# A change to a kernel

A Trainium2 kernel in raw Bass. Each change is traced through the code before it is run; then its result is given, and at the end why.

## The inputs

From the reference program:

~~~python
D_MODEL = 1024
BATCH = 1
SEQ = 256
DEPTH = 2
ATTN_HEADS = 8
ATTN_HEAD_DIM = 64
ATTN_WIDTH = ATTN_HEADS * ATTN_HEAD_DIM
IDX_HEADS = 4
IDX_HEAD_DIM = 64
MAX_TOPK = 256
Q_BLOCK = 128
HGRN_HEADS = 4
HGRN_KEY_DIM = 128
HGRN_VAL_DIM = 128
HGRN_F_WIDTH = HGRN_HEADS * HGRN_KEY_DIM
HGRN_WIDTH = HGRN_HEADS * HGRN_VAL_DIM
HGRN_CHUNK = 64
D_FF = -(-8 * D_MODEL // (3 * 256)) * 256
ROPE_THETA = 10000.0
EPS = 1e-6
IN_WIDTHS = (ATTN_WIDTH, ATTN_WIDTH, ATTN_WIDTH,
             IDX_HEADS * IDX_HEAD_DIM, IDX_HEAD_DIM, IDX_HEADS,
             HGRN_F_WIDTH, HGRN_F_WIDTH, HGRN_WIDTH, HGRN_WIDTH,
             D_MODEL, D_MODEL)
D_IN = sum(IN_WIDTHS)
DEPTH_2 = 1
D_MIX = D_MODEL
ATTN_WIDTH_2 = D_MIX // 2
HEAD_DIM = 64
N_HEADS = ATTN_WIDTH_2 // HEAD_DIM
CONV_WIDTH = D_MIX - ATTN_WIDTH_2
CONV_GROUPS = CONV_WIDTH // HEAD_DIM
CONV_K = 31
D_IN_2 = 3 * ATTN_WIDTH_2 + N_HEADS + 2 * CONV_WIDTH
D_FF_2 = int(math.ceil((8 * D_MODEL / 3) / 256) * 256)
def setup_inputs(seed=0):
    out = dict(first_inputs(seed))
    for name, value in second_inputs(seed + 1).items():
        if name != "x":
            out[name + "_2"] = value
    return out
def setup_inputs(seed=0):
    import zlib
    import numpy as np
    out = dict(_drawn_inputs(seed))
    spreads = {}
    factors = {'norm_mix': 4.07,
     'norm_ffn': 4.4,
     'q_norm': 8.0,
     'k_norm': 8.0,
     'hgrn_norm': 8.0,
     'hgrn_lower_bound': 6.234,
     'conv_b_2': 64.0,
     'conv_ln_g_2': 37.312,
     'conv_ln_b_2': 200.0,
     'mix_pre_g_2': 13.019,
     'mix_post_g_2': 34.224,
     'ffn_pre_g_2': 27.312,
     'ffn_post_g_2': 36.6,
     'ada_b_2': 4.0}
    for name, (base, spread) in spreads.items():
        noise = np.random.default_rng([zlib.crc32(name.encode()), seed]).standard_normal(out[name].shape)
        drawn = base * np.exp(spread * noise) if base else spread * noise
        out[name] = __import__('jax').numpy.asarray(drawn.astype(out[name].dtype))
    for name, factor in factors.items():
        out[name] = (out[name] * factor).astype(out[name].dtype)
    return out
~~~

## The kernel

This version passes the check below. Parts that the changes do not touch are left out, as marked.

~~~python
import math
from contextlib import ExitStack
import numpy as np
import concourse.bass as bass
from concourse import mybir
F32 = mybir.dt.float32
F32R = mybir.dt.float32r
I32 = mybir.dt.int32
U8 = mybir.dt.uint8
ALU = mybir.AluOpType
ACT = mybir.ActivationFunctionType
AX = mybir.AxisListType.X
P = 128
D = 1024
T = 256
NT = T // P
KC = D // P
DH = 64
H = 8
IH = 4
TOPK = 64
RH = 4
# ... lines 23 to 25 left out
CONV_K = 31
SCALE = DH ** -0.5
# ... lines 28 to 34 left out
UC = 256
# ... lines 36 to 77 left out
UNITS = plan_units()
U0 = {b: min(n for n, u in enumerate(UNITS) if u[1] == b) for b in range(3)}
UOUT = {b: min(n for n, u in enumerate(UNITS) if u[0] in ("out", "tout") and u[1] == b) for b in range(3)}
# ... lines 81 to 96 left out
NTH_NORM = {1: 0, 3: 1, 4: 2, 5: 3}
# ... lines 98 to 109 left out
    count, bank, last, out, free_at = {"act": 0, "dve": 0, "gu": 0}, 0, {}, [], []
# ... lines 111 to 134 left out
BANKS, MOD_FREE = plan_banks()
def build(nc, a, out):
    base = (nc.sbuf_base + 31) // 32 * 32
    def at(name, shape, dt, off_kb):
        return nc.alloc_sbuf_tensor_at(name, shape, dt, offset=base + int(off_kb * 1024))[:]
# ... lines 140 to 142 left out
    xT = at("xT", [P, KC, T], F32, 96)
    hh = at("h_hi", [P, KC, T], F32R, 104)
    hl = at("h_lo", [P, KC, T], F32R, 112)
    hn = at("h_norm", [P, KC, T], F32, 120)
    rel = at("rel", [P, IH, T], F32, 120)
    ytm = at("y_tm", [P, NT, 512], F32, 120)
    scr = at("scratch", [P, RH, T], F32, 124)
# ... lines 150 to 183 left out
    prT = at("probsT", [P, H, NT, P], F32, 167)
# ... lines 185 to 187 left out
    ya_h = at("ya_hi", [P, 4, T], F32R, 175)
    ya_l = at("ya_lo", [P, 4, T], F32R, 179)
# ... lines 190 to 208 left out
    cv = at("conv_acc", [P, 4, T], F32, 188)
    diag = [at(f"conv_diagonal{j}", [P, P], F32, (194, 155, 148, 124)[j // 8] + 0.5 * (j % 8)) for j in range(CONV_K)]
    yc_h = at("conv_out_hi", [P, 4, T], F32R, 148)
    yc_l = at("conv_out_lo", [P, 4, T], F32R, 155)
    sgate = at("conv_gate", [P, 2, T], F32, 192)
    lfa = at("f_abs", [8, T], F32, 152)
# ... lines 215 to 221 stand in the diff
    gain_diag = at("gain_diagonal", [P, KC, P], F32, 160)
    top = [base + 199 * 1024]
    def small(name, shape, dt=F32):
        t = nc.alloc_sbuf_tensor_at(name, shape, dt, offset=top[0])[:]
# ... lines 226 to 231 left out
    ones = small("ones", [P, P])
# ... lines 233 to 243 left out
    den = small("row_sum", [P, NT, H])
    cact = small("c_act", [P, KC])
    mod = small("mod", [P, 6, KC])
    gain = small("gain2", [P, 4, KC])
# ... lines 248 to 252 left out
    ident = con[:, 0:P]
# ... lines 254 to 259 left out
    S = [nc.alloc_psum_tensor(f"stream{i}", [P, 512], F32)[:] for i in range(4)]
    A = [nc.alloc_psum_tensor(f"steps{i}", [P, 512], F32)[:] for i in range(4)]
    sem = nc.alloc_semaphore
    class Event:
        def __init__(self, name, n=1):
            self.sem, self.n, self.seen = sem(name), n, 0
        def at(self, b, i=0):
            return self.sem, b * self.n + i + 1
        def upto(self, b):
            return self.sem, (b + 1) * self.n
# ... lines 270 to 272 left out
        def step(self):
            self.count += 1
            self.last = (self.sem, self.count)
            return self.sem, 1
        def mark(self, event):
            event.seen += 1
            self.last = (event.sem, event.seen)
            return event.sem, 1
    landed = [sem(f"raw_landed{i}") for i in range(RAW)]
    ada_landed = [sem(f"ada_landed{i}") for i in range(2)]
    split_hi, split_lo, unit_done = sem("split_hi"), sem("split_lo"), sem("unit_done")
# ... lines 284 to 286 left out
    evac = {"act": sem("evac_by_act"), "dve": sem("evac_by_dve")}
# ... lines 288 to 291 left out
    n_sq, n_ms, n_rs, n_hn, n_hi, n_lo = (Event(n, k) for n, k in (
# ... lines 293 to 301 left out
    x_turned, x_set, o_sq2, o_rs2 = Event("x_turned", 4), Event("x_tm_set", 4), Event("out_squares", 4), Event("out_rstd", 2)
# ... lines 303 to 306 left out
    evac["mod"] = ada_read.sem
# ... lines 308 to 314 left out
    a_lg, a_mx, a_ex, a_pt, a_pte, a_pv, a_y, a_yt, a_hi, a_lo = (Event(n, k) for n, k in (
        ("logits", 8), ("row_max_set", 2), ("probs_set", 2), ("probs_transposed", 6), ("probsT_set", 6),
        ("attended", 2), ("y_scaled", 2), ("y_transposed", 2), ("ya_hi_set", 2), ("ya_lo_set", 2)))
    r_k, r_m, r_lv, r_o, r_sq, r_var, r_rs, r_y, r_hi, r_lo, r_free, r_copy = (
        Event(n, k) for n, k in (
# ... lines 320 to 322 left out
    k_long, k_pack = Event("keys_decayed", 6), Event("keys_packed", 7)
    flip_set = Event("reversed_ident_set")
    r_back, r_back_set = Event("values_turned_back"), Event("values_reversed")
    r_diag, m_half = Event("diagonals_taken", 2), Event("merge_half", 2)
# ... lines 327 to 339 stand in the diff
        return UNITS[m][2]
    def unit(b, name):
        return next(m for m, u in enumerate(UNITS) if u[1] == b and u[2] == name and u[0] in ("tm", "tw", "fm"))
    def ncols(m):
# ... lines 344 to 346 left out
    def bank(m, i=0):
        return S[BANKS[m][0][i]]
    def evacuated(m):
        return evac[evac_engine(UNITS[m])], BANKS[m][2]
    HEAD_ORDER = (0, 2, 1, 3, 4, 6, 5, 7)
    conv_bank = bank(UOUT[2] + 3)
    turn_bank = [bank(UOUT[2] + j) for j in range(3)]
    row_bank = [turn_bank[1:3], [turn_bank[2], conv_bank]]
    sum_x, rest_x, rs_x = den[:, 0, 4:8], den[:, 1, 2:4], mx[:, 0, 0:2]
    def logit_bank(B, h):
        c = (h // 2) % 2
        return B[h % 2 + 2 * (h // 4)][:, T * c:T * c + T]
    def level_bank(i):
        return A[LEVEL_BANK[i]].rearrange("p (c q) -> p c q", c=RH)
# ... lines 361 to 367 left out
    def load_ada(sp, i):
        b, j = i // ADA_LAYER, i % ADA_LAYER
        if j == 0:
            sp.wait_ge(unit_done, UOUT[b])
# ... lines 372 to 376 left out
    def load(sp, m):
# ... lines 378 to 381 left out
        if kind == "merge":
            half = slot.rearrange("p (k n) -> p k n", n=UC)
            sp.dma_start(half[:, 0:4, :], block_cols(a["w_proj_attn"], b, c, w)).then_inc(done, 16)
            sp.dma_start(half[:, 4:8, :], block_cols(a["w_proj_hgrn"], b, c, w)).then_inc(done, 16)
# ... lines 386 to 419 left out
    def _(pe):
# ... lines 421 to 455 left out
        def stream(count, before=None, between=None):
            for _ in range(count):
# ... lines 458 to 467 left out
                for e, c in BANKS[m][1]:
                    pe.wait_ge(evac[e], c)
# ... lines 470 to 488 left out
                elif kind == "tw":
                    k0 = 0 if first_half(UNITS[m]) else 4
                    for t, k in in_order(NT, 4):
# ... lines 492 to 495 left out
                        pe.matmul(dst, h_l[:, k0 + k, ts], hi[:, k, :], start=False, stop=False)
                        mm = pe.matmul(dst, h_h[:, k0 + k, ts], lo[:, k, :], start=False, stop=k0 + k == KC - 1)
                elif kind == "merge":
                    for half in range(2):
                        mm = merge_half(m, half)
                elif kind == "down" and b == 2:
                    pe.wait_ge(*f_lo.at(b, name))
# ... lines 503 to 509 stand in the diff
                    g_h, g_l = gu_h[name % 2], gu_l[name % 2]
                    pe.wait_ge(*f_lo.at(b, name))
                    for n in range(KC):
                        for k in range(2):
                            ws = (slice(None), k, slice(P * n, P * n + P))
                            mm = three(A[n // 2][:, T * (n % 2):T * (n % 2) + T], hi[ws], lo[ws], g_h[:, k, :],
# ... lines 516 to 531 left out
        def half_unit(n):
            m = cur[0]
            if n == 0:
                pe.wait_ge(*lo_at(m))
                for e, c in BANKS[m][1]:
                    pe.wait_ge(evac[e], c)
# ... lines 538 to 545 left out
        def modulation(b, g):
            if g == 0:
                pe.wait_ge(*ones_rounded.at(b))
                pe.wait_ge(evac[MOD_FREE[b][0]], MOD_FREE[b][1])
# ... lines 550 to 567 left out
        def normed(ni, pairs=range(4)):
            return {2 * j: [n_lo.at(NTH_NORM[ni], j)] for j in pairs}
# ... lines 570 to 578 left out
        def attend(b, qt, free):
            n_s = P * (qt + 1)
            qs = slice(P * qt, P * qt + P)
            B = A
            for x in free:
                pe.wait_ge(*x)
            for n, h in enumerate(HEAD_ORDER):
                if (b, qt, n) == (2, 1, 4):
                    yield
                    pe.wait_ge(*a_lo.at(2, 0))
# ... lines 589 to 596 left out
            yield
            pe.wait_ge(*a_ex.at(b, qt))
            n_t = 0
            for h in range(H):
                for s in range(qt + 1):
                    mm = pe.transpose(B[n_t // 4][:, P * (n_t % 4):P * (n_t % 4) + P], pr[:, h, P * s:P * s + P], ident)
                    n_t += 1
# ... lines 604 to 609 stand in the diff
                    pe.wait_ge(*a_pte.at(b, (0, 2)[qt] + h // (4 // (qt + 1))))
                for s in range(qt + 1):
                    mm = pe.matmul(pv[:, DH * h:DH * h + DH], prT[:, h, s, :], v[:, s, DH * h:DH * h + DH],
                                   start=s == 0, stop=s == qt)
            mm.then_inc(a_pv.sem, 1)
            yield
# ... lines 616 to 621 left out
        def last_chunk():
            for e, c in BANKS[UOUT[2] + 3][1]:
                pe.wait_ge(evac[e], c)
# ... lines 625 to 632 left out
            yield
        def gain_rows(i):
            pe.wait_ge(*g_diag.at(i))
            if i == 0:
                pe.wait_ge(*x_set.at(0, 2))
            for c in range(KC):
                mm = pe.matmul(row_bank[i][c // 4][:, P * (c % 4):P * (c % 4) + P], ones, gain_diag[:, c, :], start=True, stop=True)
# ... lines 640 to 652 stand in the diff
            pe.wait_ge(*x_norm.at(0, half))
            pe.wait_ge(*x_scaled.at(0, half))
            for k in range(4 * half, 4 * half + 4):
                for t in range(NT):
                    mm = pe.transpose(A[k // 2][:, T * (k % 2) + P * t:T * (k % 2) + P * t + P],
                                      xn[:, 2 * t + half, P * (k % 4):P * (k % 4) + P], ident)
                if k % 2:
                    mm.then_inc(h_turned.sem, 1)
        def high_parts_first():
# ... lines 662 to 664 left out
            for e, c in BANKS[m][1]:
                pe.wait_ge(evac[e], c)
            hi = wh[m % SPL].rearrange("p (k n) -> p k n", k=KC)
            lo = wl[m % SPL].rearrange("p (k n) -> p k n", k=KC)
            for j in range(4):
                pairs = [(n, k) for n in range(2) for k in (2 * j, 2 * j + 1)]
                pe.wait_ge(*n_hi.at(NTH_NORM[5], j))
# ... lines 672 to 675 left out
                pe.wait_ge(*n_lo.at(NTH_NORM[5], j))
# ... lines 677 to 680 left out
        def feed_forward(b):
            if b == 2:
# ... lines 683 to 686 left out
                pe.wait_ge(*g_set.upto(1))
# ... lines 688 to 692 left out
            pe.wait_ge(*n_rs.at(2 * b + 1))
# ... lines 694 to 719 left out
        def mixer(b):
# ... lines 721 to 767 left out
            second = attend(b, 1, [a_lo.at(b, 0)])
# ... lines 769 to 778 left out
            pe.wait_ge(*a_lo.at(b, 1))
# ... lines 780 to 783 left out
            for i in range(8):
# ... lines 785 to 788 left out
                if i == 2 or i == 6:
                    pe.wait_ge(*(r_diag.upto(b) if i == 2 else r_free.at(b, 2)))
# ... lines 791 to 803 left out
                if i == 1:
                    pe.wait_ge(*r_diag.upto(b))
                    pe.wait_ge(*evacuated(unit(b, "hi1")))
                    pe.wait_ge(*flip_set.at(b))
                    pe.matmul(A[0][:, :], flip, v[:, 1, :], start=True, stop=True).then_inc(r_back.sem, 1)
            stream(1)
            pe.wait_ge(*r_free.upto(b))
            pe.wait_ge(*r_copy.upto(b))
# ... lines 812 to 825 left out
            stream(1, {2 * j: [g_lo.at(b, j)] for j in range(4)})
            stream(3)
            feed_forward(b)
        pe.wait_ge(*ones_set.at(0))
        mixer(0)
        mixer(1)
        pe.wait_ge(*sh_lo.at(0))
# ... lines 833 to 840 stand in the diff
        next(first)
        stream(1)
        next(first)
        stream(1)
        next(second)
        pe.wait_ge(*evacuated(unit(2, "v1")))
        next(first)
        next(taps)
        next(first)
        next(taps)
        next(second)
# ... lines 852 to 869 stand in the diff
        gain_rows(0)
        stream(2)
        gain_rows(1)
        feed_forward(2)
    @block.scalar
    def _(act):
        lane = Lane("act_lane")
# ... lines 877 to 881 left out
        def f(out_, in_, func, **kw):
            return act.activation(out_, in_, func, **kw)
        def split(m):
# ... lines 885 to 890 left out
            f(wh[m % SPL][:, 0:n], raw[m % RAW][:, 0:n], ACT.Copy).then_inc(split_hi, 1)
        def step():
            cur[0] += 1
        def split_ahead():
            split(cur[0] - 1 + SPL)
# ... lines 896 to 908 left out
        def rstd(dst, src, n, ev_in, ev_out, load=True):
# ... lines 910 to 912 left out
            f(dst, src, ACT.Ln, scale=1.0 / n, bias=eps[0:dst.shape[0], :]).then_inc(*lane.step())
            act.wait_ge(*lane.last)
            f(dst, dst, ACT.Exp, scale=-0.5).then_inc(*lane.mark(ev_out))
        def shift_hi(i):
            f(xs_h[:, :, T:T + 2], mod[:, 3 * i, :].unsqueeze(2).broadcast_to([P, KC, 2]), ACT.Copy).then_inc(*lane.mark(sh_hi))
# ... lines 918 to 927 left out
        def square(ni, j):
            f(hn[:, 2 * j:2 * j + 2, :], xT[:, 2 * j:2 * j + 2, :], ACT.Square).then_inc(*lane.mark(n_sq))
        def normed_hi(ni):
            for j in range(4):
                act.wait_ge(*n_hn.at(NTH_NORM[ni], j))
                if ni < 4:
                    f(hh[:, 2 * j:2 * j + 2, :], hn[:, 2 * j:2 * j + 2, :], ACT.Copy).then_inc(*lane.mark(n_hi))
                else:
                    for k in (2 * j, 2 * j + 1):
                        ins = f(hh[:, k, :], hn[:, k, :], ACT.Identity, bias=mod[:, 3 * (ni - 4), k:k + 1])
                        ins.then_inc(*(lane.mark(n_hi) if k % 2 else lane.step()))
        def diagonal_gains(i):
            for c in range(KC):
                ins = f(gain_diag[:, c, :], ident, ACT.Copy, scale=gain[:, 2 + i, c:c + 1])
                ins.then_inc(*(lane.mark(g_diag) if c == KC - 1 else lane.step()))
        def rows_in(i):
            for n in range(2):
                act.wait_ge(*g_row.at(i, n))
# ... lines 946 to 952 stand in the diff
            act.wait_ge(*lane.last)
            f(dst[:, t:t + 1], sums[:, 2 * t + 1:2 * t + 2], ACT.Ln, scale=1.0 / D, bias=rest[:, t:t + 1]).then_inc(*lane.step())
            act.wait_ge(*lane.last)
# ... lines 956 to 968 stand in the diff
            out_squares(1, p_part.at(0, 1))
            out_factor(0)
            out_squares(2, p_part.at(0, 2))
            x_squares(0)
            out_squares(3, (unit_done, UOUT[2] + 4))
# ... lines 974 to 977 left out
            f(rs_x, rest_x, ACT.Ln, scale=1.0 / D, bias=eps).then_inc(*lane.step())
            act.wait_ge(*lane.last)
            f(rs_x, rs_x, ACT.Exp, scale=-0.5).then_inc(*lane.mark(x_rs))
            act.wait_ge(*lane.last)
            for j in (2, 3):
                f(xn[:, j, :], x_tm[:, j, :], ACT.Copy, scale=rs_x[:, 1:2]).then_inc(*lane.mark(x_scaled))
            for j in range(4):
# ... lines 985 to 996 stand in the diff
            for j in range(4):
                out_squares(j, d_part.at(2, j) if j < 3 else (unit_done, len(UNITS)))
                if j % 2:
                    out_factor(j // 2)
        def attend(b, qt):
            n_s = P * (qt + 1)
            B = A
            act.wait_ge(*a_mx.at(b, qt))
            for h in range(H):
                scale = qsc[:, H * qt + h:H * qt + h + 1] if b < 2 else SCALE
                ins = f(pr[:, h, 0:n_s], pr[:, h, 0:n_s], ACT.Exp, scale=scale, bias=mx[:, qt, h:h + 1],
                        accum_out=den[:, qt, h:h + 1])
# ... lines 1009 to 1012 left out
            yield
            n_b = 2 * (qt + 1)
            for i in range(n_b):
                act.wait_ge(*a_pt.at(b, (0, 2)[qt] + i))
                if qt == 0:
                    dst = prT[:, 4 * i:4 * i + 4, 0, :]
                else:
# ... lines 1020 to 1025 stand in the diff
            yield
        def feed_forward(b):
            if b < 2:
                f(ones_r, ones, ACT.Copy).then_inc(*lane.mark(ones_rounded))
            for i in range(FS):
# ... lines 1031 to 1047 left out
                f(gu_h[i % 2].rearrange("p c t -> p (c t)"), gu, ACT.Copy).then_inc(f_hi.sem, 1)
                lane.last = f_hi.at(b, i)
                if b < 2 and i - 1 in ADA_STEPS:
                    for j in ADA_GROUPS[ADA_STEPS.index(i - 1)]:
# ... lines 1052 to 1055 left out
                        f(ada_h[:, j % 4, :], ada_sum[:, j % 4, :], ACT.Copy).then_inc(ada_hi, 1)
# ... lines 1057 to 1064 left out
        def mixer(b, x_ready):
# ... lines 1066 to 1115 left out
            for qt in range(NT):
# ... lines 1117 to 1120 left out
                for i in range(2):
                    src = (A[2 + i] if qt == 0 else A[i]).rearrange("p (c t) -> p c t", c=2)
                    ins = f(rel.rearrange("p (c i) t -> p i c t", i=2)[:, i, :, 0:n_s], src[:, :, 0:n_s], ACT.Relu,
                            scale=DH ** -0.5)
# ... lines 1125 to 1149 left out
            first, second = attend(b, 0), attend(b, 1)
# ... lines 1151 to 1192 left out
            for i in range(8):
# ... lines 1194 to 1217 left out
                else:
                    f(AT[:, :, 2, :], level_bank(i), ACT.Copy).then_inc(*lane.mark(r_copy))
# ... lines 1220 to 1222 left out
            for i in range(2):
                act.wait_ge(*r_o.at(b, i))
                f(scr[:, 2 * i:2 * i + 2, :].rearrange("p c t -> p (c t)"), A[2 + i], ACT.Square).then_inc(*lane.mark(r_sq))
            act.preload_act_table_set("natural_log_exp_and_others")
            halves = [rso[:, 2 * i:2 * i + 2, :].rearrange("p c t -> p (c t)") for i in range(2)]
            for i in range(2):
                act.wait_ge(*r_var.at(b, i))
                f(halves[i], A[i], ACT.Ln, scale=1.0 / P, bias=eps).then_inc(*lane.step())
            act.wait_ge(*lane.last)
            for i in range(2):
                f(halves[i], halves[i], ACT.Exp, scale=-0.5).then_inc(*lane.mark(r_rs))
            tick()
            unit_in()
            f(gb[:, 6:8, :], b2(here()), ACT.Copy).then_inc(*emptied())
            act.wait_ge(*r_y.at(b))
            f(yh_h, scr, ACT.Copy).then_inc(*lane.mark(r_hi))
# ... lines 1239 to 1241 left out
            for j in range(4):
                tick()
                act.wait_ge(*g_mix.at(b, j))
                f(hh[:, 2 * j:2 * j + 2, :].rearrange("p c t -> p (c t)"), mixa[j % 2], ACT.Copy).then_inc(*lane.mark(g_hi))
            for j in range(4):
                step()
                act.wait_ge(*evacuated(UOUT[b] + j))
# ... lines 1249 to 1267 left out
        rstd(rs, A[0][:, 0:T], D, n_ms.at(4), n_rs)
        def diagonals(n):
            for j in range(8 * n, min(8 * n + 8, CONV_K)):
                o = COLS["conv_w"][0] + CONV_K * 3 + j
                ins = f(diag[j], ident, ACT.Copy, scale=par[:, o:o + 1])
                ins.then_inc(*(lane.mark(c_diag) if j in (7, 15, 23, CONV_K - 1) else lane.step()))
        tick()
# ... lines 1275 to 1280 stand in the diff
        bf = pc("b_f")[0:8, :]
        f(lfa, z, ACT.Abs, bias=bf).then_inc(*lane.step())
        act.wait_ge(*lane.last)
        f(lfa, lfa, ACT.Exp, scale=-1.0).then_inc(*lane.step())
        act.wait_ge(*lane.last)
        f(lfa, lfa, ACT.Ln, bias=1.0).then_inc(*lane.mark(c_f))
# ... lines 1287 to 1292 left out
        f(qa[DH:DH + H], ident[DH:DH + H, DH:DH + H].unsqueeze(2).broadcast_to([H, H, T]), ACT.Copy).then_inc(*lane.step())
        act.wait_ge(*c_cum.at(0))
        f(ka[DH:DH + H], lfa.unsqueeze(1).broadcast_to([H, H, T]), ACT.Copy, scale=-1.0 / SCALE).then_inc(*lane.mark(c_rows))
        act.wait_ge(*n_lo.upto(NTH_NORM[4]))
        for i, dst in enumerate((qa, ka)):
            for j in range(2):
                step()
                unit_in()
                for n in range(2):
                    ins = f(dst[0:DH, 4 * j + n:4 * j + 4:2, :], b2(here())[DH * n:DH * n + DH], ACT.Copy)
                    ins.then_inc(*(emptied() if n else lane.step()))
# ... lines 1304 to 1309 stand in the diff
            step()
            unit_in()
            f(v[:, :, UC * j:UC * j + UC], b2(here()), ACT.Copy).then_inc(*emptied())
            if j == 0:
                next(first)
                diagonals(3)
            split_ahead()
        next(first)
        next(second)
# ... lines 1319 to 1334 stand in the diff
            act.wait_ge(*lane.last)
            f(yc_h[:, c, :], cv[:, c, :], ACT.Copy).then_inc(*lane.mark(c_hi))
        diagonal_gains(0)
        tick()
# ... lines 1339 to 1348 left out
    def _(dve):
        lane = Lane("dve_lane")
        cur = [0]
        tt, ts_, stt = dve.tensor_tensor, dve.tensor_scalar, dve.scalar_tensor_tensor
# ... lines 1353 to 1362 left out
        def step():
            cur[0] += 1
        def split_ahead(behind=(0,)):
            for n in behind:
                split(cur[0] - 1 + SPL - n)
# ... lines 1368 to 1378 left out
        def fold(j, squares, done):
            dve.wait_ge(*squares)
            tt(hn[:, 2 * j, :], hn[:, 2 * j, :], hn[:, 2 * j + 1, :], ALU.add).then_inc(*lane.mark(done))
        def shift_lo(i):
            dve.wait_ge(*sh_hi.at(i))
            tt(xs_l[:, :, T:T + 2], mod[:, 3 * i, :].unsqueeze(2).broadcast_to([P, KC, 2]),
               xs_h[:, :, T:T + 2].bitcast(F32), ALU.subtract).then_inc(*lane.mark(sh_lo))
# ... lines 1386 to 1462 left out
        def qk(b, i, x):
# ... lines 1464 to 1469 left out
            tt(x, x, rot, ALU.add).then_inc(*lane.step())
            dve.wait_ge(*qk_rs.at(b, 0))
            ts_(qsc, qsc, SCALE, None, ALU.mult).then_inc(*lane.step())
# ... lines 1473 to 1475 left out
            tt(x3, x3, qss[:, i, :].unsqueeze(2).broadcast_to([P, NT * H, DH]), ALU.mult).then_inc(*lane.mark(qk_rot))
        def select(b, qt):
# ... lines 1478 to 1481 left out
            for h in range(IH):
                w = iwh[:, qt, h:h + 1]
                if h == 0:
                    ts_(sc, rel[:, h, 0:n_s], w, None, ALU.mult).then_inc(*lane.step())
# ... lines 1486 to 1490 left out
            stt(sc, seen, -NEG, sc, ALU.add, ALU.add).then_inc(*lane.step())
# ... lines 1492 to 1501 left out
            ts_(sel[:, qt, 0:n_s], sc, TAKEN, None, ALU.is_equal).then_inc(*lane.step())
            dve.wait_ge(*lane.last)
            stt(sel[:, qt, 0:n_s], sel[:, qt, 0:n_s], -NEG, seen, ALU.mult, ALU.add).then_inc(*lane.mark(s_sel))
            yield
        def attend(b, qt, bias):
            n_s = P * (qt + 1)
            B = A
            if qt:
                dve.wait_ge(*a_pt.at(b, 1))
            for n, h in enumerate(HEAD_ORDER):
# ... lines 1512 to 1515 left out
                dve.tensor_tensor_reduce(pr[:, h, 0:n_s], logit_bank(B, h)[:, 0:n_s], bias,
                                            1.0, TAKEN, ALU.add, ALU.max, mx[:, qt, h:h + 1]).then_inc(*lane.step())
# ... lines 1518 to 1520 left out
            else:
                ts_(mx[:, qt, :], mx[:, qt, :], -SCALE, None, ALU.mult).then_inc(*lane.mark(a_mx))
            yield
# ... lines 1524 to 1530 stand in the diff
            yield
            dve.wait_ge(*a_hi.at(b, qt))
            src = (B[3] if qt == 0 else B[1]).rearrange("p (c q) -> p c q", c=4)
            qs = slice(P * qt, P * qt + P)
            tt(ya_l[:, :, qs], src, ya_h[:, :, qs].bitcast(F32), ALU.subtract).then_inc(*lane.mark(a_lo))
            yield
# ... lines 1537 to 1539 left out
        def longer_blocks(i):
            first, second = halves(blk[i], 1)
            tt(blk[i + 1].unsqueeze(3), first, second, ALU.mult).then_inc(*lane.step())
        def longer_decay(b, i):
# ... lines 1544 to 1551 left out
            tt(k1, k1, ahead.unsqueeze(3).broadcast_to([P, RH, n, h]), ALU.mult).then_inc(*lane.step())
            if i < 6:
                tt(k2, k2, behind.unsqueeze(3).broadcast_to([P, RH, n, h]), ALU.mult).then_inc(*lane.mark(k_long))
            dve.wait_ge(*r_lv.at(b, 2 + i))
            tt(q2, q2, first.broadcast_to([P, RH, T // (2 * h), h]), ALU.mult).then_inc(*lane.mark(r_m))
        def take(b, i):
            h = 2 ** i
            dve.wait_ge(*(r_free.at(b, i - 1) if i else r_diag.upto(b)))
# ... lines 1560 to 1563 left out
        def sum_ada(i):
# ... lines 1565 to 1567 left out
            ts_(acc, w[:, 0, :], cact[:, 0:1], None, ALU.mult).then_inc(*lane.step())
# ... lines 1569 to 1572 left out
        def feed_forward(b):
            if b < 2:
                dve.wait_ge(*cact_set.at(0))
            for i in range(FS):
# ... lines 1577 to 1579 left out
                if late:
                    if i == 0:
                        dve.wait_ge(*n_rs.at(2 * b + 1))
# ... lines 1583 to 1615 left out
        def mixer(b):
# ... lines 1617 to 1658 left out
            first, second = attend(b, 0, sel[:, 0, 0:P]), attend(b, 1, sel[:, 1, :])
# ... lines 1660 to 1786 left out
        def setup_lb():
# ... lines 1788 to 1806 left out
            ts_(oml, lbs, -1.0, 1.0, ALU.mult, ALU.add).then_inc(*lane.mark(lb_set))
        def setup_rope():
# ... lines 1809 to 1819 left out
            for t in range(NT):
                ts_(ang[:, t, :], inv, posf[:, t:t + 1], None, ALU.mult).then_inc(*lane.step())
            for i, (dst, turn, add) in enumerate(((sinT[:, :, 32:64], 0.0, 0.0), (cosT[:, :, 0:32], 0.25, math.pi / 2))):
                k, r = rope_w[:, 1 + 2 * i], rope_w[:, 2 + 2 * i]
                dve.wait_ge(*lane.last)
                ts_(k, ang, 1 / two_pi, turn, ALU.mult, ALU.add).then_inc(*lane.step())
                dve.wait_ge(*lane.last)
                ts_(k, k, magic, magic, ALU.add, ALU.subtract).then_inc(*lane.step())
                src = ang
                for p_ in parts:
                    dve.wait_ge(*lane.last)
                    stt(r, k, -p_, src, ALU.mult, ALU.add).then_inc(*lane.step())
                    src = r
                dve.wait_ge(*lane.last)
                ts_(r, r, add, math.pi * (1 - 1e-7), ALU.add, ALU.min).then_inc(*lane.step())
# ... lines 1835 to 1837 left out
        def setup_tables():
            dve.wait_ge(*rope_trig.at(0))
            dve.tensor_copy(cosT[:, :, 32:64], cosT[:, :, 0:32]).then_inc(*lane.step())
            ts_(sinT[:, :, 0:32], sinT[:, :, 32:64], -1.0, None, ALU.mult).then_inc(*lane.step())
            dve.wait_ge(*lane.last)
        dve.memset(ones, 1.0).then_inc(*lane.mark(ones_set))
# ... lines 1844 to 1848 left out
        dve.wait_ge(*n_rs.at(4))
# ... lines 1850 to 1852 left out
        dve.memset(upad[:, :, 0:CONV_K - 1], 0.0).then_inc(*lane.step())
        ts_(vis, vis, -NEG, None, ALU.add).then_inc(*lane.step())
        def conv(taps, chunks):
            for j in taps:
                for c in chunks:
                    o = COLS["conv_w"][0] + CONV_K * c + j
                    w, src = par[:, o:o + 1], upad[:, c, j:j + T]
                    if j == 0:
                        ts_(cv[:, c, :], src, w, pc("conv_b", c), ALU.mult, ALU.add).then_inc(*lane.step())
# ... lines 1862 to 1868 stand in the diff
        dve.wait_ge(*v_sig.at(0))
        for c in range(2):
            ins = stt(upad[:, c, CONV_K - 1:PADW], cv[:, 2 + c, :], sbias[:, 1, c:c + 1], sgate[:, c, :], ALU.add, ALU.mult)
            ins.then_inc(*(lane.mark(v_set) if c else lane.step()))
        dve.wait_ge(*lane.last)
        conv(range(0, 1), (0, 1))
        split_ahead()
# ... lines 1876 to 1879 left out
        dve.wait_ge(*c_f.at(0))
        ts_(lfm, bank(m)[0:8, 0:T], pc("b_f")[0:8, :], 0.0, ALU.add, ALU.min).then_inc(*emptied())
        dve.wait_ge(*lane.last)
        tt(lfm, lfm, lfa, ALU.subtract).then_inc(*lane.step())
        dve.wait_ge(*lane.last)
        for t in range(NT):
            s = slice(P * t, P * t + P)
            dve.tensor_tensor_scan(lfa[:, s], ones[0:8, :], lfm[:, s], lfa[:, P * t - 1:P * t] if t else 0.0,
                                      ALU.mult, ALU.add).then_inc(*(lane.mark(c_cum) if t else lane.step()))
# ... lines 1889 to 1903 left out
        first, second = (attend(2, qt, vis[:, T - P * (qt + 1):T]) for qt in range(NT))
# ... lines 1905 to 1907 left out
        next(second)
        next(first)
        conv(range(18, 22), (2,))
        next(first)
        conv(range(22, 26), (2,))
        next(second)
# ... lines 1914 to 1928 stand in the diff
        for c in range(4):
            dve.wait_ge(*c_hi.at(0, c))
            tt(yc_l[:, c, :], cv[:, c, :], yc_h[:, c, :].bitcast(F32), ALU.subtract).then_inc(*lane.mark(c_lo))
        def gained_out(i, j):
            dve.wait_ge(*g_set.at(i, j % 2))
            dve.wait_ge(*o_sq2.at(i, j))
            tt(yg[:, j, :], A[j], gain_row[i][:, j % 2, :], ALU.mult).then_inc(*lane.step())
# ... lines 1936 to 1943 left out
        dve.wait_ge(*x_set.upto(0))
# ... lines 1945 to 1951 left out
        tt(rest_x, sum_x[:, 0:4:2], sum_x[:, 1:4:2], ALU.add).then_inc(*lane.mark(x_ms2))
        dve.wait_ge(*x_rs.at(0))
        for j in range(2):
            ts_(xn[:, j, :], x_tm[:, j, :], rs_x[:, 0:1], None, ALU.mult).then_inc(*lane.mark(x_norm))
# ... lines 1956 to 1967 stand in the diff
        low(0)
        low(1)
        affine(3)
        low(2)
        low(3)
        split_ahead()
# ... lines 1974 to 2030 left out
~~~

## The check

Each version is built for the chip and then run in the instruction-level simulator with its race detector on. The run must end, and the outputs must be finite and agree with the reference within bounds. A version can fail by a data race, a semaphore race, a deadlock, NaN or inf, wrong values, a read of memory that it has not written, or a refusal by the build. The simulator fills memory that was never written with NaN and refuses most reads of bytes that still belong to an earlier tile.

## Change 1, to the kernel above

~~~diff
--- before.py
+++ after.py
@@ -215,7 +215,8 @@
     lfm = at("f_min", [8, T], F32, 153)
     y2 = at("y2", [P, KC, T], F32, 128)
     ytmp = at("y2_term", [P, 2, T], F32, 136)
-    x_tm = at("x_tm", [P, 4, 512], F32, 128)
+    x_tm = hn.rearrange("p (j c) t -> p j (c t)", j=4)
+    hn2 = at("h_norm_third", [P, KC, T], F32, 128)
     yg = at("y_gained", [P, 4, 512], F32, 136)
     gain_row = [at("mixer_gain_row", [P, 2, 512], F32, 144), at("ffn_gain_row", [P, 2, 512], F32, 152)]
     xn = at("x_tm_normed", [P, 4, 512], F32, 167)
@@ -327,13 +328,15 @@
     g_sig, g_scaled = Event("gates_set", 2), Event("gates_scaled", 3)
     f_act, q_act, hg_act = Event("forget_set", 2), Event("hgrn_q_set", 2), Event("hgrn_gate_set", 2)
     g_mix, g_hi, g_lo = Event("mixed", 4), Event("mixed_hi", 4), Event("mixed_lo", 4)
+    y_pv, y_y, y_yt, y_hi, y_lo = (Event("second_" + n, 2) for n in ("attended", "y_scaled", "y_transposed", "ya_hi_set", "ya_lo_set"))
     f_gu, f_hi, f_lo = Event("gu_set", FS), Event("gu_hi_set", FS), Event("gu_lo_set", FS)
     evac["gu"] = f_gu.sem
     c_diag, c_tap, c_pe = Event("diagonals_set", 4), Event("last_chunk_summed"), Event("last_chunk_set")
+    c_fold2 = Event("conv_squares_folded")
     c_rows, v_set = Event("cum_rows_set"), Event("values_set")
-    c_f, c_cum, c_conv, c_ms, c_mu, c_cen, c_sq, c_var, c_rs, c_aff, c_act, c_hi, c_lo = (
+    c_f, c_cum, c_fold, c_ms, c_mu, c_cen, c_sq, c_var, c_rs, c_aff, c_act, c_hi, c_lo = (
         Event(n, k) for n, k in (
-            ("f_parts", 1), ("cum_set", 1), ("conv_set", 1), ("conv_sum", 1), ("conv_mean", 1),
+            ("f_parts", 1), ("cum_set", 1), ("conv_folded", 1), ("conv_sum", 1), ("conv_mean", 1),
             ("conv_centred", 1), ("conv_squares", 1), ("conv_var", 1), ("conv_rstd", 1), ("conv_affine", 4),
             ("conv_silu", 4), ("conv_hi_set", 4), ("conv_lo_set", 4)))
     def name_of(m):
@@ -503,7 +506,9 @@
                     mm = turned(hi, lo, gu_h[name % 2], gu_l[name % 2], 0, name == 0, d_part if name == FS - 1 else None)
                 elif kind == "tout":
                     y_h, y_l, k0 = (ya_h, ya_l, 2 * name) if name < 2 else (yc_h, yc_l, 2 * name - 4)
-                    pe.wait_ge(*(a_lo.upto(2) if name < 2 else c_lo.at(0, k0 + 1)))
+                    if name == 0:
+                        pe.wait_ge(*a_lo.at(2, 0))
+                    pe.wait_ge(*(y_lo.at(0, name) if name < 2 else c_lo.at(0, k0 + 1)))
                     mm = turned(hi, lo, y_h, y_l, k0, name == 0, p_part if name == 3 else None)
                 elif kind == "down":
                     ready(0)
@@ -604,6 +609,24 @@
                     if n_t % 4 == 0:
                         mm.then_inc(a_pt.sem, 1)
             yield
+            if (b, qt) == (2, 1):
+                for half in range(2):
+                    for h in range(4 * half, 4 * half + 4):
+                        if h % 2 == 0:
+                            pe.wait_ge(*a_pte.at(b, 2 + h // 2))
+                        for s in range(2):
+                            mm = pe.matmul(B[2 * half][:, DH * (h - 4 * half):DH * (h - 4 * half) + DH], prT[:, h, s, :],
+                                           v[:, s, DH * h:DH * h + DH], start=s == 0, stop=s == 1)
+                    mm.then_inc(y_pv.sem, 1)
+                for half in range(2):
+                    yield
+                    pe.wait_ge(*y_y.at(0, half))
+                    for c in range(2):
+                        mm = pe.transpose(B[1 + 2 * half][:, P * c:P * c + P],
+                                          ytm[:, 1, 256 * half + P * c:256 * half + P * c + P], ident)
+                    mm.then_inc(y_yt.sem, 1)
+                yield
+                return
             pv = B[2] if qt == 0 else B[0]
             for h in range(H):
                 if h % (4 // (qt + 1)) == 0:
@@ -640,13 +663,8 @@
                 if c % 4 == 3:
                     mm.then_inc(g_row.sem, 1)
         def turn_x(j):
-            if j < 3:
-                for e, c in BANKS[UOUT[2] + j][1]:
-                    pe.wait_ge(evac[e], c)
-            else:
-                pe.wait_ge(*x_set.at(0, 0))
             for c in range(4):
-                mm = pe.transpose(turn_bank[j % 3][:, P * c:P * c + P], xT[:, 4 * (j % 2) + c, P * (j // 2):P * (j // 2) + P],
+                mm = pe.transpose(A[(j + 1) % 4][:, P * c:P * c + P], xT[:, 4 * (j % 2) + c, P * (j // 2):P * (j // 2) + P],
                                   ident)
             mm.then_inc(x_turned.sem, 1)
         def turn_h(half):
@@ -833,8 +851,16 @@
         stream(1, gained(4))
         norm_sum(4)
         stream(1)
-        stream(7, normed(4))
+        pe.wait_ge(*n_rs.at(4))
+        turn_x(0)
+        turn_x(1)
+        stream(4, normed(4))
+        turn_x(2)
+        stream(1)
+        turn_x(3)
+        stream(2)
         pe.wait_ge(*c_rows.at(0))
+        pe.wait_ge(*x_set.upto(0))
         first = attend(2, 0, [evacuated(unit(2, "k1"))])
         second = attend(2, 1, [a_pte.at(2, 1)])
         taps = last_chunk()
@@ -852,18 +878,13 @@
         next(taps)
         next(taps)
         next(second)
-        for j in range(3):
-            turn_x(j)
-        pe.wait_ge(*c_pe.at(0))
-        pe.wait_ge(*c_conv.at(0))
-        for k in range(4):
-            mm = pe.matmul(conv_bank[:, T:2 * T], ones, cv[:, k, :], start=k == 0, stop=k == 3)
+        pe.wait_ge(*c_fold.at(0))
+        mm = pe.matmul(conv_bank[:, T:2 * T], ones, scr[:, 0, :], start=True, stop=True)
         mm.then_inc(c_ms.sem, 1)
         next(second)
-        turn_x(3)
-        pe.wait_ge(*c_sq.at(0))
-        for k in range(4):
-            mm = pe.matmul(conv_bank[:, 0:T], ones, scr[:, k, :], start=k == 0, stop=k == 3)
+        next(second)
+        pe.wait_ge(*c_fold2.at(0))
+        mm = pe.matmul(conv_bank[:, 0:T], ones, scr[:, 0, :], start=True, stop=True)
         mm.then_inc(c_var.sem, 1)
         next(second)
         stream(2)
@@ -946,7 +967,7 @@
                 f(gain_row[i][:, n, :], row_bank[i][n], ACT.Copy).then_inc(*lane.mark(g_set))
         def x_turned_in(j):
             act.wait_ge(*x_turned.at(0, j))
-            f(x_tm[:, j, :], turn_bank[j % 3], ACT.Copy).then_inc(*lane.mark(x_set))
+            f(x_tm[:, j, :], A[(j + 1) % 4], ACT.Copy).then_inc(*lane.mark(x_set))
         def row_factor(dst, sums, rest, t, event):
             act.wait_ge(*lane.last)
             f(rest[:, t:t + 1], sums[:, 2 * t:2 * t + 1], ACT.Identity, scale=1.0 / D, bias=eps).then_inc(*lane.step())
@@ -956,13 +977,13 @@
             f(dst[:, t:t + 1], dst[:, t:t + 1], ACT.Exp, scale=-0.5).then_inc(*lane.mark(event))
         def out_squares(j, ready):
             act.wait_ge(*ready)
-            f(hn[:, 2 * j:2 * j + 2, :].rearrange("p c t -> p (c t)"), A[j], ACT.Square, accum_out=den[:, 0, j:j + 1])\
+            f(hn2[:, 2 * j:2 * j + 2, :].rearrange("p c t -> p (c t)"), A[j], ACT.Square, accum_out=den[:, 0, j:j + 1])\
                 .then_inc(*lane.mark(o_sq2))
         def out_factor(t):
             row_factor(rs_t, den[:, 0, 0:4], den[:, 1, 0:2], t, o_rs2)
         def x_squares(j):
             act.wait_ge(*x2_new.at(0, j))
-            f(hn[:, 2 * j:2 * j + 2, :].rearrange("p c t -> p (c t)"), x_tm[:, j, :], ACT.Square, accum_out=sum_x[:, j:j + 1])\
+            f(hn2[:, 2 * j:2 * j + 2, :].rearrange("p c t -> p (c t)"), x_tm[:, j, :], ACT.Square, accum_out=sum_x[:, j:j + 1])\
                 .then_inc(*(lane.mark(x_sq2) if j == 3 else lane.step()))
         def mixer_out():
             out_squares(0, p_part.at(0, 0))
@@ -985,12 +1006,12 @@
                 if j == 2:
                     act.wait_ge(*h_turned.at(0, 2))
                     for k in (4, 5):
-                        f(hn[:, k, :], A[2][:, T * (k % 2):T * (k % 2) + T], ACT.Identity, scale=gain[:, 1, k:k + 1],
+                        f(hn2[:, k, :], A[2][:, T * (k % 2):T * (k % 2) + T], ACT.Identity, scale=gain[:, 1, k:k + 1],
                           bias=mod[:, 3, k:k + 1]).then_inc(*lane.step())
                     act.wait_ge(*lane.last)
                 else:
                     act.wait_ge(*n_hn.at(NTH_NORM[5], j if j < 2 else 2))
-                f(hh[:, 2 * j:2 * j + 2, :], hn[:, 2 * j:2 * j + 2, :], ACT.Copy).then_inc(*lane.mark(n_hi))
+                f(hh[:, 2 * j:2 * j + 2, :], hn2[:, 2 * j:2 * j + 2, :], ACT.Copy).then_inc(*lane.mark(n_hi))
             rows_in(1)
         def final_out():
             act.preload_act_table_set("natural_log_exp_and_others")
@@ -1020,6 +1041,13 @@
                     dst = prT[:, 2 * i:2 * i + 2, :, :].rearrange("p h s q -> p (h s) q")
                 f(dst, B[i].rearrange("p (n q) -> p n q", n=4), ACT.Copy).then_inc(*lane.mark(a_pte))
             yield
+            if (b, qt) == (2, 1):
+                for half in range(2):
+                    act.wait_ge(*y_yt.at(0, half))
+                    f(ya_h[:, 2 * half:2 * half + 2, P:2 * P], B[1 + 2 * half][:, 0:256].rearrange("p (c q) -> p c q", c=2), ACT.Copy)\
+                        .then_inc(*lane.mark(y_hi))
+                yield
+                return
             act.wait_ge(*a_yt.at(b, qt))
             src = (B[3] if qt == 0 else B[1]).rearrange("p (c q) -> p c q", c=4)
             f(ya_h[:, :, P * qt:P * qt + P], src, ACT.Copy).then_inc(*lane.mark(a_hi))
@@ -1275,6 +1303,9 @@
         normed_hi(4)
         shifted_in(sgate, here(), ACT.Sigmoid, v_sig)
         tick(2)
+        act.wait_ge(*n_lo.upto(NTH_NORM[4]))
+        x_turned_in(0)
+        x_turned_in(1)
         act.preload_act_table_set("natural_log_exp_and_others")
         unit_in()
         z = bank(here())[0:8, 0:T]
@@ -1304,6 +1335,8 @@
                 split_ahead()
                 if not (i and j):
                     diagonals(2 * i + j)
+                if i != j:
+                    x_turned_in(2 + i)
         first, second = attend(2, 0), attend(2, 1)
         next(first)
         for j in range(2):
@@ -1319,16 +1352,13 @@
         act.wait_ge(*c_tap.at(0))
         f(cv[:, 3, :], conv_bank[:, 0:T], ACT.Identity, bias=pc("conv_b", 3)).then_inc(*lane.mark(c_pe))
         next(second)
-        for j in range(3):
-            x_turned_in(j)
         act.wait_ge(*gains_set.at(1))
         act.wait_ge(*c_ms.at(0))
         f(rs, conv_bank[:, T:2 * T], ACT.Copy, scale=1.0 / 512).then_inc(*lane.mark(c_mu))
         act.wait_ge(*c_cen.at(0))
         f(scr, cv, ACT.Square).then_inc(*lane.mark(c_sq))
-        x_turned_in(3)
+        next(second)
         rstd(rs, conv_bank[:, 0:T], 512, c_var.at(0), c_rs)
-        next(second)
         for c in range(4):
             act.wait_ge(*c_aff.at(0, c))
             f(cv[:, c, :], cv[:, c, :], ACT.Silu, bias=pc("ln_b", c)).then_inc(*lane.mark(c_act))
@@ -1524,7 +1554,22 @@
             dve.wait_ge(*a_ex.at(b, qt))
             dve.reciprocal(den[:, qt, :], den[:, qt, :]).then_inc(*lane.step())
             dve.wait_ge(*lane.last)
-            dve.wait_ge(*a_pv.at(b, qt))
+            if (b, qt) != (2, 1):
+                dve.wait_ge(*a_pv.at(b, qt))
+            if (b, qt) == (2, 1):
+                for half in range(2):
+                    dve.wait_ge(*y_pv.at(0, half))
+                    hs = slice(4 * half, 4 * half + 4)
+                    tt(ytm[:, 1, 256 * half:256 * half + 256].rearrange("p (h d) -> p h d", h=4),
+                       B[2 * half][:, 0:256].rearrange("p (h d) -> p h d", h=4),
+                       den[:, 1, hs].unsqueeze(2).broadcast_to([P, 4, DH]), ALU.mult).then_inc(*lane.mark(y_y))
+                    yield
+                for half in range(2):
+                    dve.wait_ge(*y_hi.at(0, half))
+                    tt(ya_l[:, 2 * half:2 * half + 2, P:2 * P], B[1 + 2 * half][:, 0:256].rearrange("p (c q) -> p c q", c=2),
+                       ya_h[:, 2 * half:2 * half + 2, P:2 * P].bitcast(F32), ALU.subtract).then_inc(*lane.mark(y_lo))
+                yield
+                return
             pv = B[2] if qt == 0 else B[0]
             tt(ytm[:, qt, :].rearrange("p (h d) -> p h d", h=H), pv.rearrange("p (h d) -> p h d", h=H),
                       den[:, qt, :].unsqueeze(2).broadcast_to([P, H, DH]), ALU.mult).then_inc(*lane.mark(a_y))
@@ -1862,7 +1907,7 @@
                     else:
                         dve.wait_ge(lane.sem, lane.count + 1 - len(chunks))
                         ins = stt(cv[:, c, :], src, w, cv[:, c, :], ALU.mult, ALU.add)
-                        ins.then_inc(*(lane.mark(c_conv) if j == CONV_K - 1 and c == 2 else lane.step()))
+                        ins.then_inc(*lane.step())
         step()
         shifted_evac(cv[:, 2:4, :], 1, True)
         dve.wait_ge(*lane.last)
@@ -1914,15 +1959,26 @@
         conv(range(26, CONV_K), (2,))
         step()
         split_ahead()
+        dve.wait_ge(*lane.last)
+        tt(scr[:, 0, :], cv[:, 0, :], cv[:, 1, :], ALU.add).then_inc(*lane.step())
+        dve.wait_ge(*lane.last)
+        tt(scr[:, 0, :], scr[:, 0, :], cv[:, 2, :], ALU.add).then_inc(*lane.step())
+        dve.wait_ge(*lane.last)
+        dve.wait_ge(*c_pe.at(0))
+        tt(scr[:, 0, :], scr[:, 0, :], cv[:, 3, :], ALU.add).then_inc(*lane.mark(c_fold))
         step()
         split_ahead()
         step()
         dve.wait_ge(*c_mu.at(0))
-        dve.wait_ge(*c_pe.at(0))
         tt(cv, cv, rs.unsqueeze(1).broadcast_to([P, 4, T]), ALU.subtract).then_inc(*lane.mark(c_cen))
-        split_ahead()
+        next(second)
+        dve.wait_ge(*c_sq.at(0))
+        tt(scr[:, 0:2, :], scr[:, 0:2, :], scr[:, 2:4, :], ALU.add).then_inc(*lane.step())
+        dve.wait_ge(*lane.last)
+        tt(scr[:, 0, :], scr[:, 0, :], scr[:, 1, :], ALU.add).then_inc(*lane.mark(c_fold2))
         next(second)
         next(second)
+        split_ahead()
         dve.wait_ge(*c_rs.at(0))
         for c in range(4):
             stt(cv[:, c, :], cv[:, c, :], pc("ln_g", c), rs, ALU.mult, ALU.mult).then_inc(*lane.mark(c_aff))
@@ -1956,12 +2012,12 @@
         def affine(j):
             dve.wait_ge(*h_turned.at(0, j))
             for k in (2 * j, 2 * j + 1):
-                ins = ts_(hn[:, k, :], A[j][:, T * (k % 2):T * (k % 2) + T], gain[:, 1, k:k + 1], mod[:, 3, k:k + 1],
+                ins = ts_(hn2[:, k, :], A[j][:, T * (k % 2):T * (k % 2) + T], gain[:, 1, k:k + 1], mod[:, 3, k:k + 1],
                           ALU.mult, ALU.add)
                 ins.then_inc(*(lane.mark(n_hn) if k % 2 else lane.step()))
         def low(j):
             dve.wait_ge(*n_hi.at(NTH_NORM[5], j))
-            tt(hl[:, 2 * j:2 * j + 2, :], hn[:, 2 * j:2 * j + 2, :], hh[:, 2 * j:2 * j + 2, :].bitcast(F32), ALU.subtract)\
+            tt(hl[:, 2 * j:2 * j + 2, :], hn2[:, 2 * j:2 * j + 2, :], hh[:, 2 * j:2 * j + 2, :].bitcast(F32), ALU.subtract)\
                 .then_inc(*lane.mark(n_lo))
         affine(0)
         affine(1)
~~~

### Trace

1. The hunks in order.
- Buffers: `x_tm` moves from 128 KB to a view of `hn` at 120 KB. `hn2` is new at 128 KB.
- Events: `y_pv`, `y_y`, `y_yt`, `y_hi`, `y_lo` (two each), `c_fold` and `c_fold2` are added, and `c_conv` goes.
- PE, `tout`: `name == 0` waits `a_lo.at(2, 0)`, and names 0 and 1 wait `y_lo`.
- PE, attend (2,1): values go in halves to B[0] and B[2], transposes to B[1] and B[3].
- PE, `turn_x`: targets are A[1], A[2], A[3], A[0], and the calls move before attention.
- PE, convolution: the sums become one matmul each over `scr[:, 0, :]`.
- ACT: `x_turned_in` moves early, squares and layer-2 norms use `hn2`, and attend (2,1) writes `ya_h` in halves.
- DVE: attend (2,1) is halved, `scr` folds are added, `conv` always steps its lane, `affine` and `low` use `hn2`, and one `split_ahead` moves later.

2. Sizes around 120 KB. `hn` is 8*256*4 = 8192 bytes, so it covers 120 to 128. Rearranged with j=4, `x_tm[:, 0]` is 120–122, `[1]` is 122–124, `[2]` is 124–126 and `[3]` is 126–128. `ytm` is 2*512*4 = 4096 bytes at 120–124. `scr` is 4*256*4 = 4096 bytes at 124–128. `diag[24]` to `diag[30]` are at 124 + 0.5*(j % 8), each 512 bytes, so they cover 124–127.5. `hn2` covers 128–136 and ends where `yg` begins at 136.

3. Is `hn` free when ACT first writes `x_tm`? The write follows `act.wait_ge(*n_lo.upto(NTH_NORM[4]))`, which marks the DVE's low parts done. The PE reads `xT`, not `hn`, in `turn_x`. This opening access closes.

4. Does `x_tm` survive until its use? It is set before attention and needed in the mixer's output sum, since `x_squares` reads `x_tm[:, j, :]` after `x2_new`. In between, DVE attend (2,0) writes `ytm[:, 0, :]`, exactly the bytes of `x_tm[:, 0]`, and (2,1) writes `ytm[:, 1, ...]` over `x_tm[:, 1]`. `diagonals(3)` writes 124–127.5 over `x_tm[:, 2]` and most of `x_tm[:, 3]`. The squares in `scr` then cover 124–128 entirely. `x_turned_in` is called once per j and the later calls are removed. The residual is lost on every schedule.

5. Are those overwrites races? The PE has `pe.wait_ge(*x_set.upto(0))` before the first attention. DVE writes `ytm` only after `a_pv` or `y_pv`, so it follows all four `x_set` marks through the PE. The `diagonals(3)` write is on ACT, the same engine as `x_turned_in`; the Trainium skill's page "PSUM — Partial Sum Buffer" calls the ScalarE queue strict FIFO. These overwrites are destructive but carry an order.

6. Convolution fold. The new DVE lines come after `conv(range(26, CONV_K), (2,))`: wait for its own lane, `tt(scr[:, 0, :], cv[:, 0, :], cv[:, 1, :], ALU.add)`, lane wait, add `cv[:, 2, :]`, and only then `dve.wait_ge(*c_pe.at(0))`. `scr[:, 0, :]` is 124–125, which is `diag[24]` and `diag[25]`. Who still reads those? The PE's `last_chunk`, which sums chunk 3 through the diagonals; `c_tap` and then ACT's `c_pe` announce its end.

7. Could an earlier wait cover the taps? PE order is: `next(second)`, `next(first)`, `next(taps)`, `next(first)`, `next(taps)`, `next(second)`, and then two more `next(taps)`, followed by `next(second)`. The second `next(second)` on the PE finishes the logits of (2,1) after the yield at n == 4. The DVE's second printed `next(second)`, just before `conv(26..)`, takes the row maxima and so waits for those logits. It does not wait for the two remaining tap parts. The body of `last_chunk` is left out. ACT marks `c_diag` at j = 7, 15, 23 and 30, which matches four parts of taps, putting 24 to 30 in the last part.

8. `step(); split_ahead()` stands between that conv and the fold. Its slot wait is left out. A wait on `unit_done` for a unit streamed before the taps cannot cover them, and `stream(2)` comes only after the final attention steps. Nothing printed orders the first two folds after the PE's read of `diag[24]` and `diag[25]`. Before the change, ACT's `scr` write followed `c_cen`, whose DVE instruction followed `c_pe`. The new writer comes ahead of that guard. The Trainium skill's page "Trainium Architecture — The Big Picture" states that engines run in parallel and synchronise only through semaphores, so this is an unordered write against a read.

9. Does the third fold repair anything? `c_fold` follows `c_pe`, so the matmul into `conv_bank[:, T:2T]` reads a finished sum. But the two earlier writes have already gone. ACT's squares then overwrite `scr` after `c_cen`, which follows `c_mu` and so the PE's `c_ms` matmul. That later access closes.

10. Could the run stop first? PE `second` now yields at n == 4, after logits, after transposes, after both value halves, after the half-0 transposes and after half 1. That is six, and six calls are printed. DVE `second` needs five calls if it has the same n == 4 yield, and five are printed. ACT: c_sq, then `next(second)` waits `y_yt` 1 and 2. The PE gives 1 after `y_y` 1, then waits `c_fold2`. The DVE gives that after `c_sq`, then does half 1. ACT then reaches `rstd`, whose `c_var` has been issued. No cycle.

11. PSUM in the halves. Writing B[0] waits `a_pte.at(b, 2)`, its evacuation. B[2] for head 4 waits index 4. B[1] and B[3] transposes follow indices 3 and 5. DVE reads B[0] while the PE writes B[2], different banks. For `turn_x(3)`, A[0] held the norm sum, and `n_rs` is waited before the first turn. `x_set.upto(0)` precedes the next logits. These close.

12. `tout` 0 waits `a_lo.at(2, 0)` and `y_lo` 1, and `tout` 1 waits `y_lo` 2, so every half of `ya_l` is written first. The `hn2` moves are consistent in `affine`, `low` and the ACT parts.

13. Ranking. The overwritten residual is certain, but shows only later, in the mixer's output sum. The `scr` fold against the tap reads of `diag[24]` and `diag[25]` happens in mid-run and has no printed order, so the race detector should meet it first. What remains uncertain is the left-out tap partition and the wait inside `split_ahead`. The forecast is a data race, with the lost residual as the alternative.

Verdict before the run: it fails with a data race (chance of passing: 3 in 100).

### Result

The version failed with a data race.

~~~text
RaceCondition: Single-core race (core 0)
WRITE(scratch_67) without proper synchronization with prior op READ(conv_diagonal24_163) which is PE instruction #6719, but this WRITE is only synchronized with PE instructions through #6710.
Prior Instruction I-7874 :  PE Matmult wait:S[diagonals_set]>=4 out=[dt.float32@stream2_set:[[512, 128], [1, 256]]] in=[dt.float32@conv_in_137_set+882:[[1144, 128], [1, 256]], dt.float32@conv_diagonal24_163_set:[[128, 128], [1, 128]]] start_tensor_calc=False stop_tensor_calc=False tile_size=(128, 128) tile_position=(0, 0) 
Current Instruction I-13332 : DVE TensorTensor wait:S[split_lo]>=142 out=[dt.float32@scratch_67_set:[[1024, 128], [1, 256]]] in=[dt.float32@conv_acc_138_set:[[1024, 128], [1, 256]], dt.float32@conv_acc_138_set+256:[[1024, 128], [1, 256]]] op=AluOpType.add  update:S[dve_lane]++1
~~~

## Trying a fix

Step 8 found it: `scratch_67` is the first fold's `scr[:, 0, :]`, unordered after PE #6719 reading `conv_diagonal24_163`; the known sync stops at #6710. `c_pe` must precede that fold. Step 4's lost residual needs `xT`'s bytes; `tout` 0 likely overwrites A[3], so needs both `y_lo`.

~~~diff
--- before.py
+++ after.py
@@ -216,5 +216,5 @@
     y2 = at("y2", [P, KC, T], F32, 128)
     ytmp = at("y2_term", [P, 2, T], F32, 136)
-    x_tm = hn.rearrange("p (j c) t -> p j (c t)", j=4)
+    x_tm = xT.rearrange("p (j c) t -> p j (c t)", j=4)
     hn2 = at("h_norm_third", [P, KC, T], F32, 128)
     yg = at("y_gained", [P, 4, 512], F32, 136)
@@ -509,5 +509,5 @@
                     if name == 0:
                         pe.wait_ge(*a_lo.at(2, 0))
-                    pe.wait_ge(*(y_lo.at(0, name) if name < 2 else c_lo.at(0, k0 + 1)))
+                    pe.wait_ge(*(y_lo.upto(0) if name < 2 else c_lo.at(0, k0 + 1)))
                     mm = turned(hi, lo, y_h, y_l, k0, name == 0, p_part if name == 3 else None)
                 elif kind == "down":
@@ -967,5 +967,5 @@
                 f(gain_row[i][:, n, :], row_bank[i][n], ACT.Copy).then_inc(*lane.mark(g_set))
         def x_turned_in(j):
-            act.wait_ge(*x_turned.at(0, j))
+            act.wait_ge(*x_turned.upto(0))
             f(x_tm[:, j, :], A[(j + 1) % 4], ACT.Copy).then_inc(*lane.mark(x_set))
         def row_factor(dst, sums, rest, t, event):
@@ -1304,7 +1304,4 @@
         shifted_in(sgate, here(), ACT.Sigmoid, v_sig)
         tick(2)
-        act.wait_ge(*n_lo.upto(NTH_NORM[4]))
-        x_turned_in(0)
-        x_turned_in(1)
         act.preload_act_table_set("natural_log_exp_and_others")
         unit_in()
@@ -1336,6 +1333,7 @@
                 if not (i and j):
                     diagonals(2 * i + j)
-                if i != j:
-                    x_turned_in(2 + i)
+                if i > j:
+                    for n in range(4):
+                        x_turned_in(n)
         first, second = attend(2, 0), attend(2, 1)
         next(first)
@@ -1961,9 +1959,9 @@
         split_ahead()
         dve.wait_ge(*lane.last)
+        dve.wait_ge(*c_pe.at(0))
         tt(scr[:, 0, :], cv[:, 0, :], cv[:, 1, :], ALU.add).then_inc(*lane.step())
         dve.wait_ge(*lane.last)
         tt(scr[:, 0, :], scr[:, 0, :], cv[:, 2, :], ALU.add).then_inc(*lane.step())
         dve.wait_ge(*lane.last)
-        dve.wait_ge(*c_pe.at(0))
         tt(scr[:, 0, :], scr[:, 0, :], cv[:, 3, :], ALU.add).then_inc(*lane.mark(c_fold))
         step()
~~~

`c_pe` follows `c_tap`, so the fold follows the tap reads, and the DVE already waited for it. `x_tm` replaces `xT` only after all four transposes and `n_lo`; the copies run where `x_turned_in(3)` already waited, so no new cycle appears. Waiting for both `y_lo` marks needs nothing from `tout`. The risks are a left-out late use of `xT` and further faults hidden behind this one; passing is somewhat likelier than failing. Chance of passing: 70 in 100.

The patched version passed the check.

The pass, not repeated on a chip, confirms that the first fold placed after `c_pe` ends the reported race. The patch cures it, giving up any overlap of two folds with the last taps. The `x_tm` move makes all four copies wait for all four transposes; no run tested it alone. `y_lo.upto(0)` rests on the left-out `turned`, delays `tout` 0 until both halves end, and is unproven.

## Why change 1 failed

Deciding rule: engines run in parallel and are ordered only by semaphores (the Trainium skill's page "Trainium Architecture — The Big Picture"), so a wait protects only the accesses that stand behind it. Before the change the first write to these bytes after the taps was ACT's square after `c_cen`, whose DVE instruction followed the `c_pe` wait. A chip can be harmed: an early fold would replace tap weights.

The trace in hindsight. The forecast was right. Steps 6 to 8 decided it, and they hold.

Step 7 inferred the tap partition from `c_diag` because `last_chunk` is left out, and step 8 left the wait inside `split_ahead` open. The message settles the outcome: a tap read behind the fourth `c_diag` mark was not covered when the fold wrote. Step 5 rests the order between `diagonals(3)` and `x_turned_in` on FIFO issue alone, where the printed waits carry it: the PE waits `x_set.upto(0)` before the logits, and ACT waits `a_mx` of (2,0) before `diagonals(3)`.

Step 4's second fault, the overwritten residual, follows from the printed offsets, but the race ended the run before any values were compared. The patched version lacks it: `x_tm` is a view of `xT` at 96 KB, clear of `ytm`, the diagonals and `scr`.

Step 12 checked the halves of `ya_l` that `tout` reads, but not the banks that it writes. With `y_lo` 1 alone, nothing printed orders `tout` 0 after the second half's last read of B[3], which is A[3]. Whether that was a fault depends on left-out lines.

To carry over. When a new instruction becomes the first writer of a scratch buffer that shares bytes with operands, check that a wait, direct or through another engine, orders that first write after all their readers, and not merely the final one in its chain.
